# A change to a kernel

A Trainium2 kernel in Tile. Each change is traced through the code before it is run; then its result is given, and at the end why.

## The inputs

From the reference program:

~~~python
D_MODEL = 1024
BATCH = 1
SEQ = 1024
DEPTH = 1
DEC_BATCH = 8
DEC_SEQ = 8
PAST_LEN = 8192
PAGE_SIZE = 128
MIX_WIDTH = D_MODEL // 2
HEAD_SIZE = 64
N_HEADS = MIX_WIDTH // HEAD_SIZE
D_DECAY_LORA = 64
D_AAA_LORA = 64
D_MV_LORA = 32
D_GATE_LORA = 128
POOL_WIDTH = D_MODEL // 2
POOL_WINDOWS = (2, 4, 8, 16)
N_POOL_GROUPS = len(POOL_WINDOWS)
POOL_GROUP = POOL_WIDTH // N_POOL_GROUPS
POOL_BUF = max(POOL_WINDOWS) - 1
D_FF = 4 * D_MODEL
N_BRANCHES = 2
RWKV_COLS = 3 * MIX_WIDTH + D_DECAY_LORA + D_AAA_LORA + D_GATE_LORA
IN_COLS = RWKV_COLS + POOL_WIDTH + N_BRANCHES * D_MODEL
RWKV_SPLITS = (MIX_WIDTH, 2 * MIX_WIDTH, 3 * MIX_WIDTH,
               3 * MIX_WIDTH + D_DECAY_LORA, 3 * MIX_WIDTH + D_DECAY_LORA + D_AAA_LORA)
NORM_EPS = 1e-6
GN_EPS = 64e-5
kernel_name = "rwkv7_pool_gated_hybrid_step"
V_NAMES = ("v0", "v1", "v2")
~~~

The reference program's inputs, by name, type and shape:

~~~text
x_prompt: float32 [1, 1024, 1024]
x_sample: float32 [8, 8, 1024]
state_shift: float32 [1, 8, 1792]
state_pool: float32 [1, 8, 15, 512]
state_wkv: float32 [1, 8, 8, 64, 64]
c_prompt: float32 [1, 1024]
c_sample: float32 [8, 1024]
w_ada_mix: float32 [1, 1024, 3072]
b_ada_mix: float32 [1, 3072]
norm_mix: float32 [1, 1024]
w_in: float32 [1, 1024, 4352]
mu_shift: float32 [1, 1792]
w0: float32 [1, 512]
w2: float32 [1, 64, 512]
a0: float32 [1, 512]
a2: float32 [1, 64, 512]
g2: float32 [1, 128, 512]
v0: float32 [0, 512]
v1: float32 [0, 512, 32]
v2: float32 [0, 32, 512]
k_k: float32 [1, 512]
k_a: float32 [1, 512]
r_k: float32 [1, 8, 64]
ln_w: float32 [1, 512]
ln_b: float32 [1, 512]
pool_w: float32 [1, 4, 128, 128]
pool_scale: float32 [1, 512]
w_br_rwkv: float32 [1, 512, 1024]
w_br_pool: float32 [1, 512, 1024]
w_out: float32 [1, 1024, 1024]
w_ada_mlp: float32 [1, 1024, 3072]
b_ada_mlp: float32 [1, 3072]
norm_mlp: float32 [1, 1024]
w_ff1: float32 [1, 1024, 4096]
w_ff2: float32 [1, 4096, 1024]
norm_final: float32 [1024]
~~~

## The kernel

This version passes the check below. Parts that the changes do not touch are left out, as marked.

~~~python
import math
from contextlib import ExitStack
import numpy as np
import concourse.bass as bass
import concourse.tile as tile
from concourse import mybir
F32 = mybir.dt.float32
F32R = mybir.dt.float32r
BF16 = mybir.dt.bfloat16
AF = mybir.ActivationFunctionType
ALU = mybir.AluOpType
AX = mybir.AxisListType
PSUM = bass.MemoryType.PSUM
DRAM = bass.MemoryType.DRAM
P = 128
D = 1024
NPR = 1024
NSEQ = 8
TS = 8
NT = NPR + NSEQ * TS
# ... lines 21 to 28 left out
for _name, _w in (("mu", 14), ("w0", 4), ("a0", 4), ("k_k", 4), ("k_a", 4), ("r_k", 4), ("ln_w", 4), ("ln_b", 4),
                  ("pool_scale", 4), ("norm_mix", 8), ("norm_mlp", 8), ("norm_final", 8), ("b_mix", 24), ("b_mlp", 24)):
    PC[_name] = _n
    _n += _w
NPAR = _n
KC = {}
_n = 0
for _name, _w in (("ident", 128), ("bones", 128), ("strict", 64), ("incl", 64), ("strict8", 64), ("incl8", 64),
# ... lines 37 to 40 left out
def const_table():
# ... lines 42 to 46 left out
    put("ident", np.eye(P))
# ... lines 48 to 64 left out
class Clocks:
    TABLE = {AF.Sqrt: 1, AF.Exp: 2, AF.Tanh: 2}
    OVER = {"vector": 80, "scalar": 95}
    def __init__(self, pace):
        self.pace, self.on = pace, False
        self.busy = {"vector": [], "scalar": [], "gpsimd": [], "sync": []}
        self.seen, self.slots, self.table = {}, {}, 0
    def region(self, ap):
        w = ap.ap[0][0] or 1
        p0, lo = ap.offset // w, ap.offset % w
        return p0, p0 + ap.ap[0][1], lo, lo + sum(st * (n - 1) for st, n in ap.ap[1:]) + 1
# ... lines 76 to 87 left out
    def last(self, name):
        return max([self.slots.get(name, (0.0,))[0]] + [max(x) for x in self.seen.get(name, {}).values()])
    def new(self, key, bufs, ap):
        ring = self.slots.setdefault(key, [])
        free = self.last(ring[-bufs]) if len(ring) >= bufs else 0.0
        ring.append(ap.tensor.name)
        self.slots[ap.tensor.name] = (free,)
    def free(self, key, bufs, k=1):
        ring = self.slots.get(key, [])
        return max([self.last(ring[j - bufs]) for j in range(k) if len(ring) >= bufs - j] or [0.0])
# ... lines 98 to 110 left out
    def op(self, eng, name, a, kw):
# ... lines 112 to 114 left out
        if "dma" in name:
            t = max([self.pace.t, self.touch(out, False)] + [self.touch(x, True) for x in ins])
            t += 2000 + out.shape[0] * n * 4 / 220 if out.shape[0] <= P else 4000
        else:
            m = max([n] + [math.prod(x.shape[1:]) for x in ins])
            if eng == "scalar":
                ns = 160 + 0.9 * n
                tb = self.TABLE.get(next((x for x in a[2:3]), None), 0)
# ... lines 123 to 126 left out
            elif name == "reciprocal":
# ... lines 128 to 136 left out
            t = max([self.pace.t - 4000, self.touch(out, False)] + [self.touch(x, True) for x in ins])
# ... lines 138 to 164 left out
class Need:
# ... lines 166 to 169 left out
    def __call__(self):
        return self.at() <= self.k.pace.t
class Room:
# ... lines 173 to 177 left out
    def __call__(self):
        return self.at() <= self.k.pace.t
class Either:
    def __init__(self, pace, live):
        self.pace, self.live = pace, live
    def when(self, r):
        return r.at() if hasattr(r, "at") else math.inf if callable(r) else r
    def ok(self, r):
        return r() if callable(r) else r <= self.pace.t
# ... lines 187 to 193 left out
class Pace:
# ... lines 195 to 197 left out
    def run(self, back, fore=(), until=lambda: False):
        live = {i: 0.0 for i in range(len(fore))}
        since, stuck, idle = {}, 0, False
        busy = True
        while (live or busy) and not until():
            for i in sorted(live):
                r = live[i]
                if r() if callable(r) else r <= self.t:
                    since.setdefault(i, self.t)
                    if busy and not idle and not self.split() and self.t - since[i] < getattr(r, "wait", 0):
                        continue
                    del since[i]
                    idle = False
                    try:
                        r = next(fore[i])
                        live[i] = r if callable(r) else self.t + r
                    except StopIteration:
                        del live[i]
                    break
            else:
                r = "idle"
                if busy:
                    try:
                        r = next(back)
                    except StopIteration:
                        busy = False
                idle = r == "idle"
                if idle and live:
                    x = [r.at() if hasattr(r, "at") else r for r in live.values() if hasattr(r, "at") or not callable(r)]
                    was, self.t = self.t, max([self.t] + [min(x)] if x else [self.t])
                    stuck = stuck + 1 if self.t == was else 0
                    if stuck > 1000:
                        raise RuntimeError(str((self.t, x, live)))
class Job:
    def __init__(self, halves, begin=None, chunks=None, tags=("mm", "mm", "mm"), after=None, xs=None):
        self.halves, self.begin, self.chunks, self.tags, self.after, self.xs = halves, begin, chunks or CH, tags, after, xs
        self.hold = None
class Unit:
    def __init__(self, w, go, after=None):
        self.w, self.go, self.after = w, go, after
class K:
    def __init__(self, tc, io):
        self.tc, self.io = tc, io
        self.n = 0
        self.nw = 0
        self.pace = Pace()
        self.clocks = Clocks(self.pace)
# ... lines 245 to 250 left out
    def nm(self, s):
        self.n += 1
        return f"{s}_{self.n}"
    def par(self, name, b=0):
        c = PC[name] + b
        return self.part[:, c:c + 1]
    def kc(self, name):
        o, w = KC[name]
        return self.kct[:, o:o + w]
    def mm(self, out, lhsT, rhs, **kw):
        n, mode = math.prod(rhs.shape[1:]), tuple(32 if v <= 32 else 64 if v <= 64 else 128 for v in (lhsT.shape[0], math.prod(lhsT.shape[1:])))
        if mode != self.mode:
            self.pace.t += 150 if self.clocks.on else 200
        self.mode = mode
        if self.clocks.on:
            self.pace.t = max(self.pace.t, self.clocks.ready(lhsT, rhs), self.clocks.touch(out, False) if kw.get("start") else 0.0)
        self.pace.t += n / 2.4 + 14 if rhs.dtype == F32R else self.took(n, mode)
        self.product(out, lhsT, rhs)
        return self.nc.tensor.matmul(out, lhsT, rhs, **kw)
# ... lines 270 to 277 left out
    def product(self, out, *ins):
        if self.clocks.on:
            for x in ins:
                self.clocks.note(x, self.pace.t, True)
            self.clocks.note(out, self.pace.t + 180, False)
# ... lines 283 to 286 left out
    def tr(self, out, in_, ident):
        if self.mode != (P, P):
            self.pace.t += 150 if self.clocks.on else 200
        self.mode = (P, P)
        if self.clocks.on:
            self.pace.t = max(self.pace.t, self.clocks.ready(in_), self.clocks.touch(out, False))
        self.pace.t += 2 * math.prod(ident.shape[1:]) / 2.4 + 3
        self.product(out, in_)
        self.nc.tensor.transpose(out, in_, ident)
    def weights(self, src):
# ... lines 297 to 304 left out
        nc.scalar.activation(hi, raw, AF.Copy)
        (nc.gpsimd if n % 2 and n >= self.solo else nc.vector).tensor_tensor(lo, raw, hi.bitcast(F32), op=ALU.subtract)
        return [(hi[:, q * 128:(q + 1) * 128], lo[:, q * 128:(q + 1) * 128]) for q in range(4)]
    def split(self, t, src):
# ... lines 309 to 312 left out
        nc.scalar.activation(hi, raw, AF.Copy)
        nc.vector.tensor_tensor(lo, raw, hi.bitcast(F32), op=ALU.subtract)
        return [(hi[:, q * 128:(q + 1) * 128], lo[:, q * 128:(q + 1) * 128]) for q in range(4)]
    def mm3(self, ps, w, xh, xl, first, last, **kw):
        self.mm(ps, w[0], xh, start=first, stop=False, **kw)
        self.mm(ps, w[0], xl, start=False, stop=False, **kw)
        self.mm(ps, w[1], xh, start=False, stop=last, **kw)
    def ps(self, tag):
        return self.pp.tile([P, 512], F32, tag=tag, bufs=self.pb[tag], name=self.nm(tag))
    def stream(self, jobs, order=None):
        flat = order or [(j, h) for j in jobs for h in range(len(j.halves) if isinstance(j, Job) else 1)]
        heavy = [k for k, (j, h, *qs) in enumerate(flat) if isinstance(j, Unit) or isinstance(j, Job) and (not qs or qs[0] == 0)]
        W = {}
        def load():
            if heavy:
                j, h = flat[heavy.pop(0)][:2]
                w = j.w if isinstance(j, Unit) else j.halves[h]
                W[id(j), h] = w() if callable(w) else self.weights(w)
        for _ in range(4 if self.deep else 2):
            load()
        return self.products(flat, W, load)
    def products(self, flat, W, load):
        for j, h, *qs in flat:
            if isinstance(j, Unit):
                yield from j.go(W.pop((id(j), h)))
                load()
                if j.after:
                    j.after()
                continue
            if not isinstance(j, Job):
                yield from j()
                continue
            if h == 0 and (not qs or qs[0] == 0):
                while j.hold and j.hold not in self.done:
                    yield "idle"
                j.consume = j.begin()
                j.pss = [self.ps(t) for _, t in zip(j.chunks, j.tags)]
            w = W[id(j), h]
            if not qs or qs[-1] == 3:
                del W[id(j), h]
            last = len(j.halves) - 1
            xh, xl = j.xs()
            for q in qs or range(4):
                for (c0, n), ps in zip(j.chunks, j.pss):
                    self.mm3(ps[:, :n], w[q], col(xh[4 * h + q], c0, n), col(xl[4 * h + q], c0, n),
                             h == 0 and q == 0, h == last and q == 3)
                    yield
            if qs and qs[-1] < 3:
                continue
            load()
            if h == last:
                for (c0, n), ps in zip(j.chunks, j.pss):
                    j.consume(c0, n, ps)
                if j.after:
                    j.after()
    def row(self, pool, tag, bufs, dt=F32, w=NT):
        return pool.tile([P, w], dt, tag=tag, bufs=bufs, name=self.nm(tag))
    def wt(self, over=None, dt=F32):
        t = self.row(self.p1, "wt", 5, dt)
        if over is not None and self.clocks.on:
            self.clocks.slots[t.tensor.name] = (self.clocks.last(over.tensor.name),)
        return t
    def ada_load(self):
        nc = self.nc
        c = self.cp.tile([P, 8, 9], F32, name="cT")
        nc.scalar.dma_start(c, self.io["cT"])
        self.sT = self.cp.tile([P, 8, 32], F32, name="sT")
        nc.gpsimd.memset(self.sT, 0.0)
        th = self.sT[:, :, 0:9]
# ... lines 382 to 390 stand in the diff
                ws.append(tile_of())
                if not isinstance(gap, tuple):
                    nc.sync.dma_start(ws[i], self.io[name][2 * k2 + i, g])
            yield gap[k2] if isinstance(gap, tuple) else gap if k2 else gap + lead
# ... lines 395 to 410 stand in the diff
    @staticmethod
    def blocks(c0, n):
        return [c0 + o for o in range(0, n - 128, 128)] + [c0 + n - 128]
    def stats(self, po, t, blocks, first, last):
        for i, b in enumerate(blocks):
            m = len(blocks) if first and i == 0 else 1
            self.mm(po[:, i:i + m], t[:, b:b + 128], self.kc("one0")[:, :m], start=first and i == 0, stop=last and i == len(blocks) - 1)
    def rms(self, po, col, blocks, out, pool, gap=2000):
        nc = self.nc
        k = len(blocks)
        r = self.cp.tile([P, 16], F32, tag="rt", bufs=2, name=self.nm("rt"))[:, :k]
        nc.scalar.activation(r, po[:, col:col + k], AF.Sqrt, bias=self.eps[:, 0:1], scale=1.0 / D)
        nc.vector.reciprocal(r, r)
        R = self.row(pool, "R", 1, w=(5 if pool is self.p2 else 9) * 128).rearrange("p (b j) -> p b j", j=128)
        nc.vector.tensor_copy(R[:, :k, :], r.unsqueeze(2).to_broadcast([P, k, 128]))
        yield gap
        for i in range(0, k, 4):
            m = min(4, k - i)
            ps = self.ps("wc")
            for j in range(m):
                self.tr(ps[:, j * 128:(j + 1) * 128], R[:, i + j, :], self.kc("ident"))
            for j in range(m):
                if j + 1 < m and blocks[i + j + 1] == blocks[i + j] + 128:
                    continue
                a = j
                while a > 0 and blocks[i + a - 1] == blocks[i + a] - 128:
                    a -= 1
                nc.scalar.activation(out[:, blocks[i + a]:blocks[i + j] + 128], ps[:, a * 128:(j + 1) * 128], AF.Copy)
            yield 500
    def rinv(self, ps, n, out, scale, eps):
        nc = self.nc
        nc.scalar.activation(out, ps[:, :n], AF.Sqrt, bias=self.eps[:, eps:eps + 1], scale=scale)
        for a in range(0, n, 182):
            nc.vector.reciprocal(out[:, a:min(a + 182, n)], out[:, a:min(a + 182, n)])
    def halves(self, src, hi, lo):
        self.nc.scalar.activation(hi, src, AF.Copy)
        self.nc.vector.tensor_tensor(lo, src, hi.bitcast(F32), op=ALU.subtract)
    def sums(self, hi, lo):
        ps = self.ps("w")[:, :hi.shape[1]]
        for i, x in enumerate((hi, lo)):
            self.mm(ps, self.bones, x, start=i == 0, stop=i == 1)
        return ps
    def modulate(self, h, xn, g, am, kb, c0=0, n=NT, o=0):
        nc = self.nc
        m = min(n, NPR - c0)
        nc.scalar.activation(h[:, c0 - o:c0 - o + m], xn[:, c0 - o:c0 - o + m], AF.Identity, bias=am[:, kb, 0:1], scale=g[:, kb, 0:1])
        if m < n:
            hv = h[:, NPR - o:NT - o].rearrange("p (q t) -> p q t", t=TS)
            xv = xn[:, NPR - o:NT - o].rearrange("p (q t) -> p q t", t=TS)
            nc.gpsimd.tensor_tensor(hv, xv, g[:, kb, 1:9].unsqueeze(2).to_broadcast([P, 8, 8]), op=ALU.mult)
            nc.gpsimd.tensor_tensor(hv, hv, am[:, kb, 1:9].unsqueeze(2).to_broadcast([P, 8, 8]), op=ALU.add)
    def start(self, st, order):
        nc, io = self.nc, self.io
        self.am = self.cp.tile([P, 24, 9], F32, name="am")
        g = self.cp.tile([P, 8, 9], F32, name="g1")
# ... lines 466 to 472 stand in the diff
        nc.scalar.activation(rt[:, 0:1], self.eps[:, 0:1], AF.Sqrt)
        xs = []
        t = None
        for kb in range(8):
            x = self.row(st, "x", 8)
            nc.sync.dma_start(x, io["xT"][kb])
# ... lines 479 to 518 stand in the diff
    def w_in(self, b):
        return [self.io["w_in"][b][:, h * 512:(h + 1) * 512] for h in range(2)]
    def hx_rows(self):
        return self.hh, self.hl
    def px(self):
        return self.row(self.pxp, "px", 2, w=PXW)
    def rwkv_cols(self, b, act=None, tags=("mm", "mm", "mm")):
        nc = self.nc
        S = {}
        dst = self.d_x[b]
        def begin():
            px = S["px"] = self.px()
            pv = S["pv"] = px[:, 1025:1097].rearrange("p (q t) -> p q t", t=9)
            nc.gpsimd.memset(px[:, 0:1], 0.0)
            nc.gpsimd.tensor_copy(pv[:, :, 0], self.sst[:, b, :])
            def consume(c0, n, ps):
                m = min(n, NPR - c0)
                nc.scalar.activation(px[:, 1 + c0:1 + c0 + m], ps[:, :m], AF.Copy)
                if m < n:
                    nc.scalar.activation(pv[:, :, 1:9], ps[:, m:n].rearrange("p (q t) -> p q t", t=TS), AF.Copy)
            return consume
        def after():
            px, pv = S["px"], S["pv"]
            nc.gpsimd.tensor_copy(self.ns[:, b, 0:1], px[:, NPR:NPR + 1])
            nc.gpsimd.tensor_copy(self.ns[:, b, 1:9], pv[:, :, 8])
            d = self.row(self.pxp, "d", 1, w=PXW)
            s = self.pxp.tile([P, 64], F32, tag="ds", bufs=1, name=self.nm("ds"))
            mu = self.par("mu", b)
            nc.scalar.activation(d[:, :1096], px[:, 1:1097], AF.Copy, scale=self.mu1[:, b:b + 1])
            dv = d[:, 1024:1096].rearrange("p (q t) -> p q t", t=9)
            nc.vector.scalar_tensor_tensor(d[:, :NPR], px[:, :NPR], mu, d[:, :NPR], op0=ALU.mult, op1=ALU.add)
            nc.vector.scalar_tensor_tensor(s.rearrange("p (q t) -> p q t", t=TS), pv[:, :, 0:8], mu, dv[:, :, 1:9],
                                           op0=ALU.mult, op1=ALU.add)
            if act:
                act(d[:, :NPR])
                act(s)
            nc.sync.dma_start(dst[:, :NPR], d[:, :NPR])
            nc.sync.dma_start(dst[:, NPR:NT], s)
            self.done.add(("X", b))
        return Job(self.w_in(b), begin, tags=tags, after=after, xs=self.hx_rows)
    def gate(self, b, dst):
        nc = self.nc
        S = {}
        def begin():
            th = S["th"] = self.px()
            return lambda c0, n, ps: nc.scalar.activation(th[:, c0:c0 + n], ps[:, :n], AF.Tanh, scale=0.5)
        return Job(self.w_in(b), begin, after=lambda: nc.sync.dma_start(dst, S["th"][:, :NT]), xs=self.hx_rows)
    def pool_cols(self, g):
        nc = self.nc
        S = {}
        def begin():
            px = S["px"] = self.px()
            ext = S["ext"] = self.psm()
            ev = ext.rearrange("p (q t) -> p q t", t=23)
            nc.sync.dma_start(ev[:, :, 0:15], self.io["spool"][:, g])
            nc.gpsimd.memset(px[:, 0:15], 0.0)
            def consume(c0, n, ps):
                m = min(n, NPR - c0)
                nc.scalar.activation(px[:, 15 + c0:15 + c0 + m], ps[:, :m], AF.Copy)
                if m < n:
                    nc.scalar.activation(ev[:, :, 15:23], ps[:, m:n].rearrange("p (q t) -> p q t", t=TS), AF.Copy)
            return consume
        def after():
# ... lines 582 to 584 left out
            nc.gpsimd.tensor_copy(pn[:, 0, :], px[:, NPR:NPR + 15])
            nc.gpsimd.tensor_copy(pn[:, 1:9, :], ev[:, :, 8:23])
            nc.sync.dma_start(self.io["o_np"][:, g], pn)
            W = NPR + 15
            A, B = self.row(self.pxp, "d", 1, w=PXW), self.px()
            s, ss, step, lo = px, ext, 1, 0
            for k in range(g + 1):
                o, os = (B if k % 2 else A), self.psm()
                lo += step
                nc.vector.tensor_tensor(o[:, lo:W], s[:, lo:W], s[:, lo - step:W - step], op=ALU.add)
                nc.vector.tensor_tensor(os[:, lo:], ss[:, lo:], ss[:, lo - step:184 - step], op=ALU.add)
                s, ss, step = o, os, step * 2
# ... lines 597 to 600 left out
            nc.vector.tensor_tensor(zf[:, :f], s[:, 15:15 + f], self.kc("icnt")[:, :f], op=ALU.mult)
# ... lines 602 to 608 left out
            self.pl[g] = (z, zs, A[:, :NT].bitcast(F32R), B[:, :NT].bitcast(F32R))
# ... lines 610 to 613 left out
    def pools(self):
        nc = self.nc
        self.pl = {}
        for g in range(4):
            plw = self.pxp.tile([P, P], F32, tag="plw", bufs=1, name=self.nm("plw"))
            nc.sync.dma_start(plw, self.io["pool_w"][:, g * 128:(g + 1) * 128])
            yield lambda: ("pool", g) in self.done
            z, zs, hi, lo = self.pl[g]
            for c0, n in CH:
                m = min(n, NPR - c0)
# ... lines 624 to 629 left out
                nc.scalar.activation(hi[:, c0:c0 + n], ps[:, :n], AF.Copy, scale=sc)
# ... lines 631 to 634 left out
    def front(self, f):
        nc, io = self.nc, self.io
        fs = slice(f * 128, (f + 1) * 128)
        X = lambda b: lambda: ("X", b) in self.done
        w2a2 = self.sm.tile([P, P], F32, tag="sw", bufs=2, name=self.nm("sw"))
        nc.sync.dma_start(w2a2, io["w2a2"][:, fs])
# ... lines 641 to 646 left out
        for c0, n in FH:
            nc.scalar.activation(kk[:, c0:c0 + n], k[:, c0:c0 + n], AF.Square, scale=self.par("k_k", f))
        hi, lo = (self.row(self.p1, "wt", 5, F32R) for _ in range(2))
# ... lines 650 to 655 left out
        for c0, n in FP:
# ... lines 657 to 659 left out
            nc.scalar.activation(t1[:, c0:c0 + n], ps[:, :n], AF.Tanh, bias=self.hp[:, f:f + 1], scale=0.5)
            ps = self.ps("w")
            self.mm(ps[:, :n], w2a2[64:128, :], wa[64:128, c0:c0 + n], start=True, stop=True)
            nc.scalar.activation(tha[:, c0:c0 + n], ps[:, :n], AF.Tanh, bias=self.hp[:, 4 + f:5 + f], scale=0.5)
# ... lines 664 to 675 left out
        for c0, n in FH:
            s, cs = slice(c0, c0 + n), slice(c0 // 64, (c0 + n) // 64)
# ... lines 678 to 681 left out
            m = min(n, NPR - c0)
            nc.scalar.activation(ev[:, c0 // 64:(c0 + m) // 64, 1:65], cut(t1[:, c0:c0 + m]), AF.Exp, scale=-HC)
            if m < n:
                nc.scalar.activation(es[:, :, 1:9], cut8(t1[:, NPR:NT]), AF.Exp, scale=-HC)
            nc.scalar.activation(t, t, AF.Exp, scale=HC)
# ... lines 687 to 711 left out
    def ra(self, d, u):
        nc, kk, r, ev, es = self.nc, d["kk"], d["r"], d["ev"], d["es"]
        C = 8 if u < 2 else 1
        cs = slice(8 * u, 8 * u + C)
        ra = self.p1.tile([P, C, 2, 64], F32, tag=f"ra{C}", bufs=2 if u < 2 else 1, name=self.nm("ra"))
        d["qs"][u] = dict(ra=ra)
        if u < 2:
            nc.vector.scalar_tensor_tensor(ra[:, :, 1, :], cut(kk[:, :NPR])[:, cs], -1.0, ev[:, cs, 0:64], op0=ALU.mult, op1=ALU.mult)
            nc.vector.tensor_tensor(ra[:, :, 0, :], cut(r[:, :NPR])[:, cs], ev[:, cs, 1:65], op=ALU.mult)
        else:
            nc.vector.scalar_tensor_tensor(cut8(ra[:, 0, 1, :]), cut8(kk[:, NPR:NT]), -1.0, es[:, :, 0:8], op0=ALU.mult, op1=ALU.mult)
            nc.vector.tensor_tensor(cut8(ra[:, 0, 0, :]), cut8(r[:, NPR:NT]), es[:, :, 1:9], op=ALU.mult)
    def scores(self, f, d):
        d["ad"], d["ao"] = self.iv(), self.sm.tile([P, 16, 32], F32, tag="ao", bufs=1, name=self.nm("ao"))
        self.nc.gpsimd.memset(d["ad"][:, NC:32, :], 0.0)
        yield from self.unit(f, d, 0)
        yield from self.unit(f, d, 2)
        yield from self.unit(f, d, 1)
    def bonus(self, f, d):
        nc, (hi, lo), v, bv = self.nc, d["q"], d["v"], self.wt(d["kk"])
        for c0, n in CH:
            s = slice(c0, c0 + n)
# ... lines 734 to 736 left out
    def unit(self, f, d, u):
        nc = self.nc
        bk, end, v, ad, ao = (d[k] for k in ("bk", "end", "v", "ad", "ao"))
        ident = self.kc("ident")
        prompt = u < 2
        c0, C = 8 * u, 8 if prompt else 1
        cs = slice(c0, c0 + C)
# ... lines 744 to 751 left out
        if prompt:
            at = Q["at"] = tl("at", [2, 64])
            ak = at[:, :, 1, :]
            strict, incl = self.kc("strict"), self.kc("incl")
        else:
            strict, incl = self.kc("strict8"), self.kc("incl8")
            ak = Q["ak"] = tl("ak", [64])
        for a in range(0, C, 4):
            m = min(4, C - a)
            us = slice(a, a + m)
            cu = slice(c0 + a, c0 + a + m)
            yield self.need(bk[:, cu], ra[:, us], banks=("w", "w"))
            pss = [self.ps("w") for _ in HB]
# ... lines 765 to 768 left out
            for h, (hs, ps) in enumerate(zip(HB, pss)):
                os = HB[1 - h]
                pv = ps[:, :m * 128].rearrange("p (c s j) -> p c s j", s=2, j=64)
                nc.vector.tensor_tensor(ab[:, us, h, 0:64], pv[:, :, 0, :], incl.unsqueeze(1).to_broadcast([P, m, 64]), op=ALU.mult)
                nc.vector.tensor_tensor(ak[hs, us, :], pv[hs, :, 1, :], strict[hs].unsqueeze(1).to_broadcast([64, m, 64]), op=ALU.mult)
                for b in range(2):
                    rq = slice(os.start + 32 * b, os.start + 32 * b + 32)
                    src = pv[rq, :, 1, 32 * b:32 * b + 32]
                    if prompt:
                        nc.scalar.activation(ad[rq, cu, :], src, AF.Copy)
                        if b == 0:
                            nc.scalar.activation(ao[rq, cu, :], pv[rq, :, 1, 32:64], AF.Copy)
# ... lines 781 to 783 left out
        if prompt:
            nc.vector.tensor_tensor(bh, bh, end[:, cs].unsqueeze(2).to_broadcast([P, C, 128]), op=ALU.mult)
        else:
            for s in range(2):
                nc.vector.tensor_tensor(cut8(bk[:, 16, s, :]), cut8(bk[:, 16, s, :]), end[:, 16:24].unsqueeze(2).to_broadcast([P, 8, 8]), op=ALU.mult)
        yield self.need(v[:, c0 * 64:(c0 + C) * 64], ra, banks=("w", "w"))
        ps, pa = self.ps("w"), self.ps("w") if prompt else None
        for i in range(C):
            for h, hs in enumerate(HB):
                c, os = c0 + i, HB[1 - h]
                self.mm(ps[hs, i * 64:(i + 1) * 64], v[hs, c * 64:(c + 1) * 64], ident[hs, hs], start=True, stop=True)
        if prompt:
            for i in range(C):
                for h, hs in enumerate(HB):
                    os = HB[1 - h]
                    self.mm(pa[os, i * 64:(i + 1) * 64], ra[hs, i, 1, :], ident[hs, hs], start=True, stop=True, tile_position=(hs.start, os.start))
        for h, hs in enumerate(HB):
            nc.scalar.activation(uv[hs, :, h, :], cut(ps[hs, :C * 64]), AF.Copy)
        if prompt:
            nc.vector.tensor_copy(at[:, :, 0, :], cut(pa))
        for a in range(0, C, 4):
# ... lines 805 to 807 left out
            for i in range(m):
                self.tr(ps[:, i * 128:(i + 1) * 128], bh[:, a + i, :], ident)
            nc.scalar.activation(ab[:, a:a + m, :, 64:128], ps[:, :m * 128].rearrange("p (c h j) -> p c h j", h=2, j=64), AF.Copy)
        if prompt:
            yield self.need(ak, uv)
            ps = self.ps("w")
            for i in range(C):
                for h, hs in enumerate(HB):
                    os = HB[1 - h]
                    self.mm(ps[os, i * 64:(i + 1) * 64], ak[hs, i, :], uv[hs, i, h, :], start=True, stop=True, tile_position=(hs.start, os.start))
            nc.scalar.activation(at[:, :, 1, :], cut(ps), AF.Copy)
    def inverse(self, d):
# ... lines 820 to 823 left out
        half = [self.kc("par")[:, i:i + 1] for i in range(2)]
        n16 = self.hv()
        nc.vector.tensor_tensor(cut32(n16), ad[:, :16, :], self.kc("m16").unsqueeze(1).to_broadcast([P, 16, 32]), op=ALU.mult)
        att = self.iv()
        for b in (slice(0, 16), slice(16, 32)):
# ... lines 829 to 833 left out
        for t in range(1, 16):
            pr = prod[:, :2 * t * t].rearrange("p (b j i) -> p b j i", b=2, i=t)
            nc.vector.tensor_tensor(pr, at[:, :, t, 0:t].unsqueeze(2).to_broadcast([P, 2, t, t]),
# ... lines 837 to 840 left out
        nc.scalar.activation(quad(ex)[:, :, :, 0, :], tt, AF.Copy, scale=half[0])
# ... lines 842 to 844 left out
        for b in (slice(0, 16), slice(16, 32)):
            nc.vector.transpose(slots(zd[:, b, :]), ex[:, b, :])
        z = self.z
        for os in HB:
            for b in range(2):
                rq = slice(os.start + 32 * b, os.start + 32 * b + 32)
                nc.gpsimd.tensor_copy(z[rq, 16, 32 * b:32 * b + 32], zd[rq, 16, :])
        d["zd"], d["xd"], d["n16"] = zd, xd, cut32(n16)
    def level(self, d):
        nc = self.nc
        ao, zd, xd, n16, z = d["ao"], d["zd"], d["xd"], d["n16"], self.z
        G = [slice(32 * g, 32 * g + 32) for g in range(4)]
        at = lambda ps, g, c: ps[g, c * 32:(c + 1) * 32]
        tp = lambda g: dict(start=True, stop=True, tile_position=(g.start, g.start))
        yield self.need(n16, xd)
        ps = self.ps("w")
# ... lines 861 to 864 left out
        nc.vector.tensor_tensor(nd, cut32(ps), self.kc("i32").unsqueeze(1).to_broadcast([P, 16, 32]), op=ALU.add)
        yield self.need(nd, zd)
        ps = self.ps("w")
# ... lines 868 to 872 left out
        for os in HB:
            for b in (1, 0):
                rq = slice(os.start + 32 * b, os.start + 32 * b + 32)
                nc.scalar.activation(z[rq, :16, 32 * b:32 * b + 32], cut32(ps)[rq], AF.Copy)
        yield self.need(ao, x32)
        ps = self.ps("w")
        for c in range(16):
            for os in HB:
                lo = slice(os.start, os.start + 32)
                self.mm(ps[os.start + 32:os.start + 64, c * 32:(c + 1) * 32], ao[lo, c, :], x32[lo, c, :], start=True, stop=True,
                        tile_position=(os.start, os.start + 32))
        pt = cut32(self.hv())
        for os in HB:
            hi = slice(os.start + 32, os.start + 64)
            nc.scalar.activation(pt[hi], cut32(ps)[hi], AF.Copy)
        yield self.need(pt, z)
        ps = self.ps("w")
        for c in range(16):
            for os in HB:
                hi = slice(os.start + 32, os.start + 64)
                self.mm(ps[os.start:os.start + 32, c * 32:(c + 1) * 32], pt[hi, c, :], z[hi, c, 32:64], start=True, stop=True,
                        tile_position=(os.start + 32, os.start))
        for os in HB:
            lo = slice(os.start, os.start + 32)
            nc.scalar.activation(z[lo, :16, 32:64], cut32(ps)[lo], AF.Copy)
    def affine(self, f, d):
        nc, z = self.nc, d["z"]
        def first(u):
            Q = d["qs"][u]
            uv, at = Q["uv"], Q["at"]
            pss = [self.ps("w") for _ in range(2)]
# ... lines 904 to 907 left out
            for a, ps in enumerate(pss):
                us = slice(4 * a, 4 * a + 4)
                pv = ps.rearrange("p (c s j) -> p c s j", s=2, j=64)
                nc.scalar.activation(at[:, us, 0, :], pv[:, :, 0, :], AF.Copy)
                nc.vector.tensor_copy(uv[HB[1], us, 0, :], pv[HB[1], :, 1, :])
                nc.scalar.activation(uv[HB[0], us, 1, :], pv[HB[0], :, 1, :], AF.Copy)
        def second(u):
            Q = d["qs"][u]
            ab, ra, w = Q["ab"], Q["ra"], Q["at"][:, :, 0, :]
            pss = [self.ps("w") for _ in range(2)]
            for i in range(8):
                for h, hs in enumerate(HB):
                    os = HB[1 - h]
                    self.mm(pss[i // 4][hs, i % 4 * 128:(i % 4 + 1) * 128], w[os, i, :], ab[os, i, h, :], start=True, stop=True,
                            tile_position=(os.start, hs.start))
            for a, ps in enumerate(pss):
                pv = ps.rearrange("p (c s j) -> p c s j", s=2, j=64)
                us = slice(4 * a, 4 * a + 4)
                nc.scalar.activation(ra[:, us, 1, :], pv[:, :, 1, :], AF.Copy)
# ... lines 927 to 934 left out
    def chain(self, f, d):
# ... lines 936 to 938 left out
        for u in range(2):
# ... lines 940 to 948 left out
            for i in range(8):
                c = 8 * u + i
                at = slice(i * 64, (i + 1) * 64)
# ... lines 952 to 963 left out
            us = slice(u * 512, (u + 1) * 512)
            if f == 3:
                nc.scalar.activation(self.y3[:, us], py, AF.Copy)
            else:
                for a in (0, 256):
                    y = self.sm.tile([P, 256], F32, tag="y", bufs=1, name=self.nm("y"))
                    nc.scalar.activation(y, py[:, a:a + 256], AF.Copy)
                    nc.sync.dma_start(self.d_y[f][:, us][:, a:a + 256], y)
            self.done.add(("c", f, u))
        nc.scalar.dma_start(self.io["o_wp"][f], S)
        self.done.add(("c", f))
    def sample(self, f, d):
# ... lines 976 to 981 left out
        nc.scalar.dma_start(s0, self.io["s0"][f])
        qm = self.kc("qm")
        um = iv()
        x, x2 = (sm.tile([P, 64], F32, tag="xs", bufs=2, name=self.nm("x")) for _ in range(2))
        yield self.need(ak, uv, s0, ra, banks=("w", "w"))
        px, ps = self.ps("w"), self.ps("w")
        for h, hs in enumerate(HB):
            os = HB[1 - h]
            self.mm(px[os, 0:64], ak[hs, 0, :], uv[hs, 0, h, :], start=True, stop=True, tile_position=(hs.start, os.start))
        for h, hs in enumerate(HB):
            os = HB[1 - h]
            self.mm(ps[os, :], ra[hs, 0, 1, :], s0[hs, :], start=True, stop=True, tile_position=(hs.start, os.start))
        nc.scalar.activation(x2, px[:, 0:64], AF.Copy)
        nc.vector.tensor_tensor(qv(um), qv(ps), qm.unsqueeze(2).to_broadcast([P, 8, 64]), op=ALU.mult)
# ... lines 996 to 1001 left out
        for h, os in enumerate((HB[1], HB[0])):
            nc.scalar.activation(uv[os, 0, h, :], px[os, 0:64], AF.Copy)
        yield self.need(uv, ab, s0)
        py = self.ps("w")
# ... lines 1006 to 1010 left out
        if f == 3:
            nc.scalar.activation(self.y3[:, NPR:NT], py[:, :64], AF.Copy)
        else:
            y = sm.tile([P, 64], F32, tag="ys", bufs=1, name=self.nm("y"))
            nc.scalar.activation(y, py[:, :64], AF.Copy)
            nc.sync.dma_start(self.d_y[f][:, NPR:NT], y)
        ums = []
        for h in range(2):
            um = iv()
            nc.vector.tensor_tensor(qv(um), uv[:, 0, h, :].unsqueeze(1).to_broadcast([P, 8, 64]),
                                    qm.unsqueeze(2).to_broadcast([P, 8, 64]), op=ALU.mult)
            ums.append(um)
# ... lines 1023 to 1026 left out
        nc.vector.tensor_tensor(qv(s0), qv(s0), end[:, 16:24].unsqueeze(2).to_broadcast([P, 8, 64]), op=ALU.mult)
        nc.vector.tensor_tensor(s0, s0, pn, op=ALU.add)
        nc.scalar.dma_start(self.io["o_ws"][f], s0)
    def post(self, f):
        nc = self.nc
        fs = slice(f * 128, (f + 1) * 128)
        last = f == 3
        if last:
# ... lines 1035 to 1039 left out
        def gate(*over):
            g2 = self.sm.tile([P, P], F32, tag="sw", bufs=2, name=self.nm("sw"))
            nc.sync.dma_start(g2, self.io["g2"][:, fs])
# ... lines 1043 to 1045 left out
            for c0, n in CH:
# ... lines 1047 to 1049 left out
                nc.scalar.activation(sg[:, c0:c0 + n], ps[:, :n], AF.Copy)
            return bv, sg
        if last:
            bv, sg = yield from gate()
        def piece(c0, n):
            s = slice(c0, c0 + n)
            yield self.need(y[:, s], wait=0)
            ps = self.ps("w")
            self.mm(ps[:, :n], self.kc("bones"), y[:, s], start=True, stop=True)
# ... lines 1059 to 1062 left out
            self.mm(ps[:, :n], self.kc("bones"), sq[:, s], start=True, stop=True)
            self.rinv(ps, n, sq[:, s], 1.0 / 64, 2)
            nc.vector.tensor_tensor(y[:, s], y[:, s], sq[:, s], op=ALU.mult)
            nc.scalar.activation(y[:, s], y[:, s], AF.Identity, bias=self.par("ln_b", f), scale=self.par("ln_w", f))
            nc.vector.tensor_tensor(y[:, s], y[:, s], bv[:, s], op=ALU.add)
            nc.vector.tensor_tensor(y[:, s], y[:, s], sg[:, s], op=ALU.mult)
        if last:
            for i, (c0, n) in enumerate(CH):
                yield lambda: ("c", 3, min(i, 1)) in self.done
                yield from piece(c0, n)
# ... lines 1073 to 1076 left out
            for c0, n in CH:
                s = slice(c0, c0 + n)
                nc.scalar.activation(hi[:, s], y[:, s], AF.Copy)
                nc.vector.tensor_tensor(lo[:, s], y[:, s], hi[:, s].bitcast(F32), op=ALU.subtract)
        else:
            hi, lo = (self.row(self.p1, "wt", 5, F32R) for _ in range(2))
            for c0, n in CH:
                self.halves(y[:, c0:c0 + n], hi[:, c0:c0 + n], lo[:, c0:c0 + n])
            for c0, n in CH:
                s = slice(c0, c0 + n)
# ... lines 1087 to 1127 left out
    def ada_fill(self):
        wt = lambda: self.wt()[:, :1024]
        asb = self.wt()[:, :512]
        yield from self.ada_part("w_ada_mix", 2, wt, asb, self.am, "b_mix", (16, 20), 5000)
    def both(self, a, fill):
        pace = self.pace
# ... lines 1134 to 1149 left out
    def run(self):
        tc, nc, io = self.tc, self.nc, self.io
        with ExitStack() as ctx:
            self.cp = ctx.enter_context(tc.tile_pool(name="cp", bufs=1))
            self.wp = Pool(self.clocks, ctx.enter_context(tc.tile_pool(name="wp", bufs=2)))
            self.hx = Pool(self.clocks, ctx.enter_context(tc.tile_pool(name="hx", bufs=1)))
            dp = ctx.enter_context(tc.tile_pool(name="dp", bufs=1, space=DRAM))
            scratch = lambda n, k: [dp.tile([P, NT], F32, name=f"{n}{i}") for i in range(k)]
            self.d_bv, self.d_y = (scratch(n, 4) for n in ("d_bv", "d_y"))
            self.d_or, self.d_op = ([scratch(n + s, 4) for s in "hl"] for n in ("d_or", "d_op"))
            self.d_th, self.d_x = scratch("d_th", 16), scratch("d_x", 14)
            self.d_t = [scratch(f"d_t{i}_", 8) for i in range(7)]
            self.pp, self.pb = Pool(self.clocks, ctx.enter_context(tc.tile_pool(name="pp", bufs=2, space=PSUM))), {"mm": 4, "w": 2, "wc": 2}
            self.part = self.cp.tile([P, NPAR], F32, name="part")
            nc.gpsimd.dma_start(self.part, io["par"])
            self.kct = self.cp.tile([P, NKC], F32, name="kct")
            nc.gpsimd.dma_start(self.kct, io["kc"])
            self.eps = self.cp.tile([P, 3], F32, name="eps")
            for i, v in enumerate((NORM_EPS, KK_EPS, GN_EPS)):
                nc.gpsimd.memset(self.eps[:, i:i + 1], v)
            self.hp = self.cp.tile([P, 16], F32, name="hp")
            for i, nme in enumerate(("w0", "a0", "k_a")):
                nc.vector.tensor_scalar(self.hp[:, 4 * i:4 * i + 4], self.part[:, PC[nme]:PC[nme] + 4], 0.5, None, op0=ALU.mult)
            nc.vector.tensor_scalar(self.hp[:, 12:16], self.hp[:, 8:12], -1.0, 1.0, op0=ALU.mult, op1=ALU.add)
            self.mu1 = self.cp.tile([P, 14], F32, name="mu1")
            nc.vector.tensor_scalar(self.mu1, self.part[:, PC["mu"]:PC["mu"] + 14], -1.0, 1.0, op0=ALU.mult, op1=ALU.add)
            self.sst = self.cp.tile([P, 14, 8], F32, name="sst")
            nc.gpsimd.dma_start(self.sst, io["sst"])
            self.ns = self.cp.tile([P, 14, 9], F32, name="ns")
            self.aq = self.cp.tile([P, 24, 9], F32, name="aq")
            self.ada_load()
            self.hh, self.hl = [], []
            for _ in range(8):
                self.hh.append(self.row(self.hx, "hx", 16, F32R))
                self.hl.append(self.row(self.hx, "hx", 16, F32R))
            with tc.manual_schedule(engines={mybir.EngineType.PE}):
                with ExitStack() as c1:
                    self.phase1(c1)
                self.p2 = ctx.enter_context(tc.tile_pool(name="p2", bufs=1, reuse_waits="tile"))
                self.deep = True
                self.phase2()
# ... lines 1191 to 1194 left out
    def phase1(self, ctx):
        tc, nc, io = self.tc, self.nc, self.io
# ... lines 1197 to 1213 left out
        with ExitStack() as cs:
            st = cs.enter_context(tc.tile_pool(name="st", bufs=1))
# ... lines 1216 to 1234 left out
        self.pace.split = lambda: self.mode != (P, P)
        self.pace.run(back, [self.chains(), self.heads(), self.pools(), self.or_rows()])
        self.clocks.on = False
        self.pace.split = lambda: True
# ... lines 1239 to 1271 left out
    def pair(self, src, hi, lo, eng=None):
        self.nc.scalar.activation(hi, src, AF.Copy)
        (eng or self.nc.vector).tensor_tensor(lo, src, hi.bitcast(F32), op=ALU.subtract)
        return [(hi[:, q * 128:(q + 1) * 128], lo[:, q * 128:(q + 1) * 128]) for q in range(4)]
    def phase2(self):
        nc, io, p = self.nc, self.io, self.p2
# ... lines 1278 to 1283 left out
        L, R = H2
# ... lines 1285 to 1289 left out
        def ada():
# ... lines 1291 to 1293 left out
            def load():
                if steps:
                    g, k2 = steps.pop(0)
                    for i in range(2):
                        t = HID()[:, :1024]
                        nc.sync.dma_start(behind(t) if (g, k2) == (0, 0) else t, io["w_ada_mlp"][2 * k2 + i, g])
                        ready.append(t)
            def tile_of():
# ... lines 1302 to 1305 left out
            for g in range(3):
                asb = p.tile([P, 512], F32, tag="sw", bufs=3, name=self.nm("asb"))
# ... lines 1308 to 1368 left out
        def norm2():
            yield lambda: "ada" in self.done
            self.mod_scale(g2, self.aq, "norm_mlp")
            for i in range(2):
                po = self.ps("wc")
                w0, w1 = T(), T()
                acc, rb = w0[:, L], w0[:, R]
# ... lines 1376 to 1417 left out
        def go(xs, banks, start, stop):
            def run(w):
                pss = banks()
                ops = xs() if callable(xs) else xs
                for q in range(4):
                    for ps, c in zip(pss, cs):
                        h = slice(c.start + HALF, c.stop + HALF)
                        self.mm3(half(ps), w[q], ops[q][:, c], ops[q][:, h], start and q == 0, stop and q == 3, skip_group_check=True)
                        yield
# ... lines 1427 to 1580 left out
        def ask(i, g, m, new):
            wf = io["w_ff2"]
            tile_of = lambda k, r: wf[g + 4 * k, (m + 4 * r) // 2][:, m % 2 * 512:m % 2 * 512 + 512]
# ... lines 1584 to 1631 left out
                    ACC[m] = [self.ps(("mm", "mm", "w", "wc")[m]) for _ in cs]
# ... lines 1633 to 1653 left out
        def last_units():
            out = []
            for ci, (c0, n) in enumerate(FCH[1:]):
                for m in range(4):
                    for g in range(4):
                        def run(w, ci=ci, c0=c0, n=n, m=m, g=g):
                            if g == 0:
                                ACC["l", ci, m] = self.ps("mm")
                            ps = ACC["l", ci, m][:, :n]
                            for q in range(4):
                                x = xo[6, g][q]
                                self.mm3(ps, w[q], x[:, c0:c0 + n], x[:, HALF + c0:HALF + c0 + n], g == 0 and q == 0, g == 3 and q == 3)
                                yield
# ... lines 1667 to 1678 left out
        def norm3():
            for gi, (c0, n) in enumerate(FCH):
                ci = gi - 1
                bl = self.blocks(0, n)
                po = self.ps("wc")
                w0, w1 = T(), T()
                acc, rb = w0[:, :n], w0[:, HALF:HALF + n]
# ... lines 1686 to 1756 left out
HALF = NT // 2
# ... lines 1758 to 1778 left out
def _pack(a):
    c = np.ascontiguousarray
    f = lambda w, m: c(w.reshape(-1, P, m, P).transpose(2, 1, 0, 3).reshape(m, P, -1))
    am = a["w_ada_mix"][0].reshape(8, P, 3 * D)
# ... lines 1783 to 1809 left out
def _unpack(o):
# ... lines 1811 to 1815 left out
    ws = o["o_ws"].reshape(8, 64, 8, 64).transpose(2, 0, 3, 1)
    return (c(y[:NPR])[None], c(y[NPR:]).reshape(NSEQ, TS, D), c(ns[:1])[None], c(npl[:1])[None], c(wp)[None, None],
            c(ns[1:])[None], c(npl[1:])[None], c(ws)[None])
def build(arrays):
    import concourse.bacc as _bacc
    nc = _bacc.Bacc("TRN2", target_bir_lowering=False, num_devices=1)
    io = {}
    for name, a in arrays.items():
        io[name] = nc.dram_tensor(f"in_{name}", a.shape, mybir.dt.from_np(a.dtype), kind="ExternalInput").ap()
    for name, shape in _OUTS:
        io[name] = nc.dram_tensor(name, shape, F32, kind="ExternalOutput").ap()
# ... lines 1827 to 1835 left out
~~~

## The check

Each version is built for the chip and then run in the instruction-level simulator with its race detector on. The run must end, and the outputs must be finite and agree with the reference within bounds. A version can fail by a data race, a semaphore race, a deadlock, NaN or inf, wrong values, a read of memory that it has not written, or a refusal by the build. The simulator fills memory that was never written with NaN and refuses most reads of bytes that still belong to an earlier tile. Tile gives a tile its slot at its first write; tiles of one tag take their slots in the order in which the code first writes them, while other ready work may be reordered; a deadlock over slots is found when the kernel is built. The race detector takes semaphore waits and drains, with what follows from them, as order. Queue order serves between TensorE's matmuls and transposes, except in the row-tile case below; on another engine it does not order a compute instruction's write after an earlier compute instruction's read, whatever the distance. It also counts as data races, when nothing orders them, two engines on one PSUM bank and 32-partition quadrant, reads included; two matmuls from different row tiles of one tiling mode into one bank and quadrant; and two Pool instructions in which different Q7 cores both read or both write the same 16 partitions, the cores being counted from each operand's start partition. A wait on an engine's compute instruction covers its earlier compute instructions. Most reads of SBUF or PSUM bytes last written under another tensor's name are refused, padding included.

## Change 1, to the kernel above

~~~diff
--- before.py
+++ after.py
@@ -382,9 +382,10 @@
         nc.scalar.activation(th, c, AF.Tanh, scale=0.5)
         nc.vector.scalar_tensor_tensor(th, th, 1.0, c, op0=ALU.add, op1=ALU.mult)
         nc.vector.tensor_scalar(th, th, 0.5, None, op0=ALU.mult)
-    def ada_part(self, name, g, tile_of, sb, dst, bias, blocks, gap, turn=2000, lead=0):
+    def ada_part(self, name, g, tile_of, sb, dst, bias, blocks, gap, turn=2000, lead=0, nb=4):
         nc = self.nc
         ps = self.ps("wc")
+        w = nb * 128
         for k2 in range(4):
             ws = []
             for i in range(2):
@@ -395,16 +396,16 @@
             for i in range(2):
                 for h in range(2):
                     q = 64 * i + 32 * h
-                    self.mm(ps[q:q + 32, :], self.sT[:, 2 * k2 + i, :], ws[i][:, h * 512:(h + 1) * 512], start=k2 == 0, stop=k2 == 3, tile_position=(0, q))
-        nc.scalar.activation(sb, ps, AF.Copy)
+                    self.mm(ps[q:q + 32, :w], self.sT[:, 2 * k2 + i, :], ws[i][:, h * w:(h + 1) * w], start=k2 == 0, stop=k2 == 3, tile_position=(0, q))
+        nc.scalar.activation(sb[:, :w], ps[:, :w], AF.Copy)
         yield turn
         po = self.ps("wc")
-        for i in range(4):
+        for i in range(nb):
             self.mm(po[:, i * 18:(i + 1) * 18], sb[:, i * 128:(i + 1) * 128], self.kc("sel"), start=True, stop=True)
         b0, step = blocks[0], blocks[1] - blocks[0]
-        pick = lambda t: t.rearrange("p (g h b) q -> p g h b q", h=2, b=4)[:, b0 // 8] if step == 4 else t.rearrange("p (h b) q -> p h b q", b=8)[:, 0:2, b0:b0 + 4]
+        pick = lambda t: t.rearrange("p (g h b) q -> p g h b q", h=2, b=4)[:, b0 // 8] if step == 4 else t.rearrange("p (h b) q -> p h b q", b=8)[:, 0:2, b0:b0 + nb]
         bb = pick(self.part[:, PC[bias]:PC[bias] + 24].unsqueeze(2))
-        nc.vector.tensor_tensor(pick(dst), po[:, :72].rearrange("p (b h q) -> p h b q", h=2, q=9), bb.to_broadcast([P, 2, 4, 9]), op=ALU.add)
+        nc.vector.tensor_tensor(pick(dst), po[:, :18 * nb].rearrange("p (b h q) -> p h b q", h=2, q=9), bb.to_broadcast([P, 2, nb, 9]), op=ALU.add)
     def mod_scale(self, g, am, norm, k0=0, k1=8):
         n = self.part[:, PC[norm] + k0:PC[norm] + k1].unsqueeze(2).to_broadcast([P, k1 - k0, 9])
         self.nc.vector.scalar_tensor_tensor(g[:, k0:k1, :], am[:, 8 + k0:8 + k1, :], 1.0, n, op0=ALU.add, op1=ALU.mult)
@@ -466,7 +467,6 @@
         aw = lambda: st.tile([P, 1024], F32, tag="aw", bufs=8, name=self.nm("aw"))
         asb = st.tile([P, 512], F32, name="asb")
         smp = st.tile([P, 8, 64], F32, name="smp")
-        nc.scalar.dma_start(smp, io["xT"][:, :, NPR:NT].rearrange("k p n -> p k n"))
         blocks = self.blocks(0, NT)
         po = self.ps("w")
         rt = self.cp.tile([P, 16], F32, tag="rt", bufs=2, name=self.nm("rt"))
@@ -479,40 +479,75 @@
             xs.append(x)
             sq = self.row(st, "sq", 3)
             nc.scalar.activation(sq, x, AF.Square)
+            nc.gpsimd.tensor_copy(smp[:, kb], x[:, NPR:NT])
             if t is None:
                 t = sq
             else:
                 nc.vector.tensor_tensor(t, t, sq, op=ALU.add)
+        aws = [aw() for _ in range(8)]
         ws = []
-        def load(i):
+        def quarter(i):
             for k in range(8):
+                ws.append(aws[k][:, i * 512:(i + 1) * 512])
+                nc.sync.dma_start(ws[-1].rearrange("p (h c) -> p h c", h=2),
+                                  io["w_ada_mix"][k, 0].rearrange("p (h c) -> p h c", h=2)[:, :, i * 256:(i + 1) * 256])
+        def pair(k2):
+            for k in (2 * k2, 2 * k2 + 1):
                 ws.append(aw())
-                nc.sync.dma_start(ws[-1], io["w_ada_mix"][k, i])
-        load(0)
+                nc.sync.dma_start(ws[-1], io["w_ada_mix"][k, 1])
+        quarter(0)
         back = self.stream(None, order)
-        self.stats(po, t, blocks, True, True)
+        quarter(1)
         rb = self.row(st, "rb", 1)
         pr, sa = slice(0, NPR), slice(NPR, NT)
-        def part(i, gaps, turn):
-            yield from self.ada_part("w_ada_mix", i, lambda: ws.pop(0), asb, self.am, "b_mix", (4 * i, 8 + 4 * i), gaps, turn)
-            self.mod_scale(g, self.am, "norm_mix", 4 * i, 4 * i + 4)
-            ks = slice(4 * i, 4 * i + 4)
-            seq = lambda t: t[:, ks, 1:9].unsqueeze(3).to_broadcast([P, 4, 8, 8])
+        def part(i, k0, nb, gaps, turn):
+            yield from self.ada_part("w_ada_mix", i, lambda: ws.pop(0), asb, self.am, "b_mix", (k0, 8 + k0), gaps, turn, nb=nb)
+            self.mod_scale(g, self.am, "norm_mix", k0, k0 + nb)
+            ks = slice(k0, k0 + nb)
+            seq = lambda t: t[:, ks, 1:9].unsqueeze(3).to_broadcast([P, nb, 8, 8])
             s4 = smp[:, ks].rearrange("p k (q t) -> p k q t", t=TS)
-            nc.vector.tensor_tensor(smp[:, ks], smp[:, ks], rb[:, sa].unsqueeze(1).to_broadcast([P, 4, 64]), op=ALU.mult)
-            nc.vector.tensor_tensor(s4, s4, seq(g), op=ALU.mult)
-            nc.vector.tensor_tensor(s4, s4, seq(self.am), op=ALU.add)
-            for kb in range(4 * i, 4 * i + 4):
+            nc.gpsimd.tensor_tensor(smp[:, ks], smp[:, ks], rb[:, sa].unsqueeze(1).to_broadcast([P, nb, 64]), op=ALU.mult)
+            nc.gpsimd.tensor_tensor(s4, s4, seq(g), op=ALU.mult)
+            nc.gpsimd.tensor_tensor(s4, s4, seq(self.am), op=ALU.add)
+            for kb in range(k0, k0 + nb):
                 x, h, hi, lo, sh = xs[kb], self.row(st, "h", 2)[:, pr], self.hh[kb], self.hl[kb], self.am[:, kb, 0:1]
                 nc.vector.scalar_tensor_tensor(h, x[:, pr], g[:, kb, 0:1], rb[:, pr], op0=ALU.mult, op1=ALU.mult)
                 nc.scalar.activation(hi[:, pr], h, AF.Identity, bias=sh)
                 nc.scalar.activation(hi[:, sa], smp[:, kb], AF.Copy)
                 nc.vector.scalar_tensor_tensor(lo[:, pr], h, sh, hi[:, pr].bitcast(F32), op0=ALU.add, op1=ALU.subtract)
                 nc.vector.tensor_tensor(lo[:, sa], smp[:, kb], hi[:, sa].bitcast(F32), op=ALU.subtract)
-        self.pace.run(iter(()), [part(0, (0, 3500, 0, 0), 1000), self.rms(po, 0, blocks, rb, st)])
-        load(1)
+        def spread():
+            k = len(blocks)
+            r = rt[:, :k]
+            nc.scalar.activation(r, po[:, :k], AF.Sqrt, bias=self.eps[:, 0:1], scale=1.0 / D)
+            nc.vector.reciprocal(r, r)
+            for i in range(0, k, 4):
+                m = min(4, k - i)
+                ps = self.ps("mm")
+                for j in range(m):
+                    self.mm(ps[:, j * 128:(j + 1) * 128], r[:, i + j:i + j + 1].to_broadcast([P, 128]), self.kc("ident"), start=True, stop=True)
+                nc.scalar.activation(rb[:, blocks[i]:blocks[i] + m * 128], ps[:, :m * 128], AF.Copy)
+        one, two = part(0, 0, 2, (0, 0, 0, 0), 0), part(0, 2, 2, (0, 0, 3000, 1500), 1500)
+        next(one)
+        next(one)
+        self.stats(po, t, blocks, True, True)
+        for _ in range(3):
+            next(one)
+        spread()
+        for _ in one:
+            pass
+        next(two)
+        for k2 in range(2):
+            gap = next(two)
+            pair(k2)
         def rest():
-            yield from part(1, (0, 0, 3000, 1500), 1500)
+            for k2 in (2, 3):
+                yield gap
+                last = next(two)
+                pair(k2)
+                yield last if k2 == 3 else 0
+            yield from two
+            yield from part(1, 4, 4, (0, 0, 3000, 1500), 1500)
             self.done.add("h")
         self.pace.run(back, [rest()], lambda: "h" in self.done)
         return back
~~~

### Trace

1. Hunks in order.
   - `ada_part`: gains `nb`; PSUM tile `ps` (tag "wc") is used over `w = nb * 128` columns, `sb` over `w`, `po` over `18 * nb`.
   - `start`: the DMA into `smp` is removed and replaced by a Pool copy per `kb`.
   - Weights: 8 `aw` tiles are filled in two column halves by `quarter`, then 8 more by `pair`.
   - `part`: gains `k0, nb`; the three `smp` operations move from Vector to Pool.
   - `spread` replaces `rms`: tile `rt`, three "mm" PSUM tiles, row `rb`.
   - Driver: generators `one` and `two` are stepped by hand; `rest` finishes `two` and runs part 1 beside `back`.

2. `ada_part` with `nb=2`. `w=256`; `ws[i]` is `[P,512]`, and `h*w:(h+1)*w` gives 0:256 and 256:512. `quarter(i)` stores source columns `h*512+i*256 .. +256` there. With i=0 these are blocks 0,1 of each half; with i=1, blocks 2,3. `part(0, 0, 2)` and `part(0, 2, 2)` pass `(k0, 8+k0)`, so step is 8 and `pick` takes `[:, 0:2, b0:b0+nb]`: blocks 0,1 and 8,9, then 2,3 and 10,11. `po[:, :36]` splits into b=2, h=2, q=9, matching `[P,2,2,9]`. Part 1 has w=512 and blocks 4:8 and 12:16. Other callers keep `nb=4`, where each expression reduces to the old one.

3. PSUM flags. The four column tiles write quadrants 0, 32, 64 and 96 of one bank at K=128, each with its own `start=k2 == 0`. The Trainium skill's PSUM page makes a `first_mm` clear cover the bank only on the quadrants written, so the four sums are independent. `stats` enters between k2=0 and k2=1 of `one`, but its `po` is tag "w", another bank. The copy reads `ps[:, :256]`, all written; the sel matmuls read `sb` 0:256. No unwritten column is read.

4. Generator count for `one`. It yields at k2=0,1,2,3 and at `turn`. Two `next` calls issue the k2=0 matmuls; three more issue k2=1,2,3 and the copy and stop at `turn`. `spread()` then runs, and only the remainder reads `rb`. Thus `rb` is written first in program order.

5. `spread`. `blocks(0,1088)` gives 0,128,...,896 and 960, nine in all. Output writes are 0:512, 512:1024 and 960:1088, covering 0:1088; the overlap receives equal values. The matmul has stationary `r` broadcast over 128 columns and moving identity, so out[m,n] = r[n]: the row form that `rb` needs. `po` columns 0:9 are finished by `stats` beforehand. `rt[:, :9]` is wholly written by the Sqrt activation. Three "mm" tiles fit the four buffers. The stationary operand's zero step lies in the free dimension, while dim 0 still steps partitions.

6. Does a new `aw` tile overwrite live weights? `quarter` puts both halves into `aws[0..7]`. Tile 9, from `pair(0)`, takes the slot of `aws[0]`. `two` k2=0 is the last reader of `aws[0]` and `aws[1]`; the first loop trip runs `gap = next(two)`, issuing those matmuls, before `pair(0)`. Middle: `pair(1)` follows k2=1. Last: in `rest`, `last = next(two)` issues k2=3 before `pair(3)`. Each release therefore precedes the new write in trace order, and its wait needs only earlier TensorE work. No cycle appears.

7. List order. `ws` holds 16 slices; `one` pops 8 and `two` pops 8, while `pair` appends k=0..7 behind. Part 1 pops exactly those 8 full tiles.

8. The "wc" ring has two buffers: `one.ps`, `one.po`, `two.ps`, `two.po`, then part 1's pair. `two.ps` is first written after `one`'s sel matmuls, with `one.ps` already copied to `asb`. Removing `rms` takes away its "wc" tiles. The fixed TensorE order never waits on a later TensorE instruction here.

9. New Pool work. `smp[:, kb]` is copied from `x[:, NPR:NT]` after its DMA, which writes the full row; all eight copies precede the parts. Every operand is SBUF and starts at partition 0, so each core keeps its own 16 partitions. Tile supplies the waits to Scalar and Vector readers. All 64 columns per `kb` are written, so no NaN source remains.

10. Can `back` read `hh` rows before they are written? Earlier all of rows 0..3 existed before `back` began; now only rows 0 and 1 do. `rest` yields 3000, 0, 3000, 1500 before `two` writes rows 2 and 3. With the clocks off, one q over three chunks costs 3*1088/2.4 + 126 = 1486 ns, plus 200 for the mode change. The gaps admit 6, 6 and 3 products, i.e. five q. If `order` walks q=0..3 of one job, or alternates two jobs, the third or fifth q would touch `hh[2]` too early.

11. That step depends on `order` (built in lines left out) and on whether `self.clocks.on` is set by then, also left out. With it on, `self.pace.t = max(self.pace.t, self.clocks.ready(lhsT, rhs), ...)` lets the first product jump time to when `hh[0]` is ready, which can use up most of the first gap. `(j, h, *qs)` already permits an order by q. The printed lines neither prove the early read nor exclude it, so it stays the main risk.

12. Part 1 raises the same question for rows 4..7: its gaps admit 12 more products (6, 3, 3). With clocks off the total is 27, while two open jobs offer 24 on half 0. The same unprinted lines decide it.

13. Weighing. Shapes, flags, weight slots, the `rb` order, the PSUM rings and Pool legality all hold on printed lines. The riskiest access is `back`'s read of `hh[2]`; only the unprinted order and clock state could close it. The riskiest access that closes in print is the reuse of `aws`, closed by `gap = next(two)` ahead of `pair(k2)`. The forecast is a narrow pass; if it fails, a read of an unwritten `hh` row would come first.

Verdict before the run: it passes the check (chance of passing: 58 in 100).

### Result

The version read memory that it had not written, or went out of bounds.

~~~text
RuntimeError: Attempt to read data for sbuf tensor hx_5_209 (id: 20) accessed memory that's uninitialized
~~~

## Trying a fix

Step 10 found it: `back` outruns `two`. The fifth row of the alternating `hh`/`hl` allocation is `hh[2]`, likely `hx_5`; 209 looks like a suffix and 20 is an id. Products need a row-count gate, whatever `order` holds; it also covers step 12's rows 4..7.

~~~diff
--- before.py
+++ after.py
@@ -240,4 +240,5 @@
         self.tc, self.io = tc, io
         self.n = 0
+        self.hready = 0
         self.nw = 0
         self.pace = Pace()
@@ -354,4 +355,6 @@
             xh, xl = j.xs()
             for q in qs or range(4):
+                while xh is self.hh and 4 * h + q >= self.hready:
+                    yield "idle"
                 for (c0, n), ps in zip(j.chunks, j.pss):
                     self.mm3(ps[:, :n], w[q], col(xh[4 * h + q], c0, n), col(xl[4 * h + q], c0, n),
@@ -517,4 +520,5 @@
                 nc.vector.scalar_tensor_tensor(lo[:, pr], h, sh, hi[:, pr].bitcast(F32), op0=ALU.add, op1=ALU.subtract)
                 nc.vector.tensor_tensor(lo[:, sa], smp[:, kb], hi[:, sa].bitcast(F32), op=ALU.subtract)
+                self.hready = kb + 1
         def spread():
             k = len(blocks)
~~~

Each product now follows both writes of its row in program order. On "idle", `Pace.run` advances time to the numeric deadline of `rest`, so `rest` proceeds and opens the gate; after part 1 the count is 8 and never blocks. No tile is added and the order within `back` stays. The remaining risk is an unprinted reader of `hh`, or a later fault hidden behind this read. Chance of passing: 82 in 100.

The patched version passed the check.

The run confirms that gating products on `hready` cures the early read; the patched version was not run on a chip. "Products need a row-count gate" is too strong: completing `two` before `back` would also order them for rows 0 to 3, as before the change. The name match rests on left-out lines, as "likely" says. `rest` still replaces 1500 by 0 and yields 3000 twice, a place to mend.

## Why change 1 failed

A matmul must stand after the writes of its operand row in program order: Tile makes a read wait only for the writes that come before it in the code, so a read written too early stays ahead of the write, on an engine under `manual_schedule` or not. Before the change, the first `pace.run` finished rows 0 to 3 with no products beside it; afterwards only modelled time protected rows 2 and 3. A chip would be harmed too, multiplying whatever bytes the row held. That such a read is refused comes from the message and the stated check.

The trace in hindsight. Step 10 reached the place and listed "3000, 0, 3000, 1500", yet did not ask why a tuple ending 3000, 1500 with turn 1500 should give 3000 twice: `yield last if k2 == 3 else 0` drops the first 1500 and `yield gap` repeats 3000. The waits total 7500 where 6000 is stated.

Step 11 holds: `order` and the clock state are left out, so how many products ran ahead stays unproved. What was false is the forecast of a narrow pass in step 13 and the verdict after it, because with the clocks off the five q of step 10 overrun both orders named there. A further printed bound was not used: `{"mm": 4, "w": 2, "wc": 2}` gives eight buffers, and `products` opens three per job in `j.pss`, so three such jobs cannot hold their sums open at once. Two jobs allow twelve products on rows 0 and 1, against the fifteen that step 10 admits with the clocks off. The forecast thus leaned on lines that are not printed.

Step 12's second risk, rows 4 to 7, is closed in the patched version for every job that takes its rows from `self.hh`, because the gate counts written rows and not time.

To carry over. When modelled waits pace reads beside the code that writes their operands, compare the reads admitted with those whose operands are already written. Where a generator is stepped by hand, list each wait it returns beside the wait actually yielded.
